# A change to a kernel

A Trainium2 kernel in Tile. Each change is traced through the code before it is run; then its result is given, and at the end why.

## The inputs

From the reference program:

~~~python
D_MODEL = 1024
BATCH = 1
SEQ = 128
DEPTH = 1
DEC_BATCH = 1
DEC_SEQ = 2048
PAST_LEN = 128
GRID_W = 64
EPS = 1e-6
A_WIDTH = D_MODEL // 2
A_HEADS = 4
A_DV = A_WIDTH // A_HEADS
A_KWIDTH = A_WIDTH // 2
A_DK = A_KWIDTH // A_HEADS
A_RANK = 16
A_TAU = 16.0
A_CHUNK = 64
B_WIDTH = D_MODEL // 4
B_KSIZE = 31
C_WIDTH = D_MODEL // 4
C_HEADS = 4
C_HEAD_DIM = C_WIDTH // C_HEADS
C_CHUNK = 128
MIX_WIDTH = A_WIDTH + B_WIDTH + C_WIDTH
D_FF = 4 * D_MODEL
N_MOD = 6
IN_SPLITS = (
    A_KWIDTH,
    2 * A_KWIDTH,
    2 * A_KWIDTH + A_WIDTH,
    2 * A_KWIDTH + 2 * A_WIDTH,
    2 * A_KWIDTH + 2 * A_WIDTH + 2 * A_RANK,
    2 * A_KWIDTH + 2 * A_WIDTH + 2 * A_RANK + 2 * B_WIDTH,
)
IN_WIDTH = 2 * A_KWIDTH + 2 * A_WIDTH + 2 * A_RANK + 2 * B_WIDTH + 2 * C_WIDTH
kernel_name = "hybrid_gla_conformer_gmlp_diffusion_step"
_drawn_inputs = setup_inputs
def setup_inputs(seed: int = 0) -> dict:
    key = jax.random.key(seed)
    ks = jax.random.split(key, 32)
    f32 = jnp.float32
    L = DEPTH
    def nrm(k, shape, scale):
        return jax.random.normal(k, shape, f32) * scale
    return {
        "x_prompt": nrm(ks[0], (BATCH, SEQ, D_MODEL), 1.0),
        "x_sample": nrm(ks[1], (DEC_BATCH, DEC_SEQ, D_MODEL), 1.0),
        "c": nrm(ks[2], (DEC_BATCH, D_MODEL), 1.0),
        "state_gla": nrm(ks[3], (DEC_BATCH, DEPTH, 2, A_HEADS, A_DK, A_DV), 1.0),
        "c_ctx": nrm(ks[4], (D_MODEL,), 1.0),
        "w_mod": nrm(ks[5], (L, D_MODEL, N_MOD * D_MODEL), 0.5 * D_MODEL ** -0.5),
        "b_mod": nrm(ks[6], (L, N_MOD * D_MODEL), 0.05),
        "norm1_g": 1.0 + nrm(ks[7], (L, D_MODEL), 0.05),
        "w_in": nrm(ks[8], (L, D_MODEL, IN_WIDTH), D_MODEL ** -0.5),
        "w_a_gate": nrm(ks[9], (L, 2, A_RANK, A_KWIDTH), A_RANK ** -0.5),
        "b_a_gate": nrm(ks[10], (L, 2, A_KWIDTH), 0.5),
        "a_norm_g": 1.0 + nrm(ks[11], (L, A_DV), 0.05),
        "w_dw": nrm(ks[12], (L, B_KSIZE, 1, B_WIDTH), B_KSIZE ** -0.5),
        "b_ln_g": 1.0 + nrm(ks[13], (L, B_WIDTH), 0.05),
        "b_ln_b": nrm(ks[14], (L, B_WIDTH), 0.05),
        "c_ln_g": 1.0 + nrm(ks[15], (L, C_WIDTH), 0.05),
        "c_ln_b": nrm(ks[16], (L, C_WIDTH), 0.05),
        "w_s": nrm(ks[17], (L, C_HEADS, C_CHUNK, C_CHUNK), C_CHUNK ** -0.5),
        "b_s": 1.0 + nrm(ks[18], (L, C_HEADS, C_CHUNK), 0.1),
        "w_out": nrm(ks[19], (L, MIX_WIDTH, D_MODEL), MIX_WIDTH ** -0.5),
        "norm2_g": 1.0 + nrm(ks[20], (L, D_MODEL), 0.05),
        "w_ff1": nrm(ks[21], (L, D_MODEL, D_FF), D_MODEL ** -0.5),
        "w_ff2": nrm(ks[22], (L, D_FF, D_MODEL), D_FF ** -0.5),
        "final_g": 1.0 + nrm(ks[23], (D_MODEL,), 0.05),
    }
def setup_inputs(seed=0):
    import zlib
    import numpy as np
    out = dict(_drawn_inputs(seed))
    spreads = {}
    factors = {'state_gla': 8.0,
     'a_norm_g': 6.779,
     'b_ln_g': 8.0,
     'b_ln_b': 8.0,
     'c_ln_g': 8.0,
     'c_ln_b': 8.0,
     'b_s': 5.139,
     'norm2_g': 4.658}
    for name, (base, spread) in spreads.items():
        noise = np.random.default_rng([zlib.crc32(name.encode()), seed]).standard_normal(out[name].shape)
        drawn = base * np.exp(spread * noise) if base else spread * noise
        out[name] = __import__('jax').numpy.asarray(drawn.astype(out[name].dtype))
    for name, factor in factors.items():
        out[name] = (out[name] * factor).astype(out[name].dtype)
    return out
~~~

## The kernel

This version passes the check below. Parts that the changes do not touch are left out, as marked.

~~~python
import itertools
from contextlib import ExitStack
import concourse.bass as bass
import concourse.tile as tile
from concourse import mybir
from concourse.masks import make_identity
from concourse._compat import with_exitstack
F32 = mybir.dt.float32
F32R = mybir.dt.float32r
U32 = mybir.dt.uint32
AF = mybir.ActivationFunctionType
ALU = mybir.AluOpType
# ... lines 13 to 15 left out
P = 128
D = 1024
KD = D // P
NT = 17
NTOK = NT * P
H = 4
DK = 64
DV = 128
CH = 64
W_CONV = 31
# ... lines 26 to 28 left out
EPS = 1e-6
# ... lines 30 to 42 left out
):
    nc = tc.nc
    V, S, G, T = nc.vector, nc.scalar, nc.gpsimd, nc.tensor
    ld = nc.sync
    st = nc.gpsimd
# ... lines 48 to 51 left out
    def act(out, in_, func, scale=1.0, bias=0.0, **kw):
        S.activation(out=out, in_=in_, func=func, scale=scale, bias=bias, **kw)
    def stt(out, in0, scalar, in1, op0, op1):
        V.scalar_tensor_tensor(out=out, in0=in0, scalar=scalar, in1=in1, op0=op0, op1=op1)
    dram = ctx.enter_context(tc.tile_pool(name="dram", bufs=1, space=DRAM))
    hT_d = [dram.tile([P, 2, KD, P], F32R, name=f"hT_d{t}") for t in range(NT)]
    qd_d = [dram.tile([P, 512], F32, name=f"qd_d{t}") for t in range(NT)]
    oi_d = [dram.tile([P, 512], F32, name=f"oi_d{t}") for t in range(NT)]
    ss_d = [dram.tile([P, 512], F32, name=f"ss_d{n}") for n in range(2 * NT)]
    mix_d = [dram.tile([P, KD, P], F32, name=f"mix_d{t}") for t in range(NT)]
    x1_d = [dram.tile([P, D], F32, name=f"x1_d{t}") for t in range(NT)]
    mod_d = dram.tile([2, 4096], F32, name="mod_d")
    h2_d = [dram.tile([P, 2, KD, P], F32R, name=f"h2_d{t}") for t in range(NT)]
    const = ctx.enter_context(tc.tile_pool(name="const", bufs=1))
    ident = const.tile([P, P], F32, name="ident")
    make_identity(nc, ident)
    dec = const.tile([P, NT, H, 2], F32, name="dec")
# ... lines 69 to 72 left out
    def raw():
        return rawp.tile([P, D], F32, tag="raw", name="raw", bufs=3)
    def xp_tile():
        return rawp.tile([P, 1536], F32, tag="xp", name="xp", bufs=3)
    def cacc():
        return rawp.tile([P, D], F32, tag="cacc", name="cacc", bufs=1)
    def zbank():
# ... lines 80 to 85 stand in the diff
    def gelu2(out, ps, tmp):
        act(tmp, ps, AF.Square)
        stt(tmp, tmp, GELU_A, ps, ALU.add, ALU.mult)
        act(tmp, tmp, AF.Tanh, scale=GELU_S)
        stt(out, tmp, 1.0, ps, ALU.add, ALU.mult)
    def fm_cols(pool, vec, n, name):
        t_ = pool.tile([P, n], F32, name=name)
        ld.dma_start(out=t_, in_=vec.rearrange("(k p) -> p k", p=P), allow_slow_non_contiguous=True)
        return t_
    def split(hi, lo, src):
# ... lines 96 to 104 stand in the diff
        sb = p1.enter_context(tc.tile_pool(name="sb1", bufs=2))
        cs = cp.tile([16, P], F32, name="cs")
        ld.dma_start(out=cs[0:8], in_=c_ctx.rearrange("(k p) -> k p", p=P))
        ld.dma_start(out=cs[8:16], in_=c[0].rearrange("(k p) -> k p", p=P))
        sg0 = cp.tile([16, P], F32, name="sg0")
        first = S.activation(out=sg0, in_=cs, func=AF.Tanh, scale=0.5)
        with tc.issue_after(first.ins):
            S.preload_act_table_set("natural_log_exp_and_others")
# ... lines 113 to 119 stand in the diff
            xt = xp_tile()[:, 0:D]
            ld.dma_start(out=xt, in_=x_rows(t))
            xn = xp_tile()[:, 0:D]
            ssq = sb.tile([P, 1], F32, name="ssq", bufs=4)
            act(xn, xt, AF.Square, accum_out=ssq)
            rstd_of(ssq, ssq, D)
            V.tensor_scalar(xn, xt, ssq, None, op0=ALU.mult)
            return xn
        xn0 = prep_load(0)
        bm = cp.tile([2, 2 * D], F32, name="bm")
        ld.dma_start(out=bm, in_=b_mod[0:1, 0:2 * D].broadcast_to([2, 2 * D]))
        g1 = fm_cols(cp, norm1_g[0], KD, "g1")
        pm = [zbank() for _ in range(4)]
        for k in range(KD):
            for hf_ in range(2):
# ... lines 135 to 148 stand in the diff
        V.tensor_copy(out=sh1, in_=pcv[:, 0])
        for cd in range(2):
            stt(s1[:, cd, :], pcv[:, 1, cd, :], 1.0, g1, ALU.add, ALU.mult)
        wh, wl = [], []
        rlr = cp.tile([P, KD, 32], F32, name="rlr")
        ld.dma_start(out=rlr, in_=w_in[0, :, C_LR:C_LR + 32].rearrange("(k p) n -> p k n", p=P))
# ... lines 155 to 165 left out
        wg = cp.tile([P, H, 2, DK], F32R, name="wg")
        wgf = sb.tile([P, H, 2, DK], F32, name="la")
# ... lines 168 to 175 left out
        wgh = sb.tile([P, H, 2, DK], F32R, name="la")
        S.copy(out=wgh, in_=wgf)
        V.tensor_tensor(out=wg, in0=wgf, in1=wgh.bitcast(F32), op=ALU.subtract)
        S.copy(out=wg[0:64], in_=wgh[0:64].bitcast(F32))
        S.copy(out=wg[96:97], in_=wgh[96:97].bitcast(F32))
        tri = [cp.tile([P, P], F32, name=f"tri{z}") for z in range(2)]
        msk = [cp.tile([P, H, CH], F32, name=f"msk{z}") for z in range(2)]
# ... lines 183 to 192 left out
        NB = 2
        lrT = [cp.tile([P, P], F32R, name=f"lrT{i}") for i in range(NB)]
        atm = [[cp.tile([P, H, CH], F32, name=f"atm{z}{i}") for i in range(NB)] for z in range(2)]
        abd = [cp.tile([P, H, P], F32, name=f"abd{i}") for i in range(NB)]
# ... lines 197 to 201 left out
        oneh = cp.tile([P, 2, 2], F32, name="oneh")
# ... lines 203 to 206 left out
        def mod_half(b, half):
            c0 = 2 * D + b * 512
            if half == 0:
                macc[0] = cacc().rearrange("p (c n) -> p c n", c=2)
            acc = macc[0]
            for kq in range(2):
                k0 = half * 4 + kq * 2
                wm = raw().rearrange("p (k n) -> p k n", k=2)
                ld.dma_start(out=wm, in_=w_mod[0, k0 * P:(k0 + 2) * P, c0:c0 + 512]
                             .rearrange("(k p) n -> p k n", p=P))
                for kk in range(2):
                    k = k0 + kk
                    for cd in range(2):
                        if k == 0:
                            V.tensor_scalar(acc[:, cd, :], wm[:, kk, :], sc[:, cd, k:k + 1], None, op0=ALU.mult)
                        else:
                            stt(acc[:, cd, :], wm[:, kk, :], sc[:, cd, k:k + 1], acc[:, cd, :], ALU.mult, ALU.add)
# ... lines 224 to 230 stand in the diff
                st.dma_start(out=mod_d[:, b * 512:(b + 1) * 512], in_=br)
        def new_ss():
            return sb.tile([P, 512], F32, name="ss", bufs=4)
        s_cur = new_ss()
# ... lines 235 to 348 stand in the diff
                    hs = slice(h * P, (h + 1) * P)
                    stt(nxt[0:64, hs], s_cur[0:64, hs], dec[0:64, t, h, cc:cc + 1], pd[0:64, hs], ALU.mult, ALU.add)
                if n == 0:
                    ctx_b = sb.tile([P, 512], F32, name="ctxb", bufs=1)
                    S.copy(out=ctx_b[64:128, :], in_=pd[64:128, :])
# ... lines 354 to 356 left out
                if n == 1:
                    for h in range(H):
                        hs = slice(h * P, (h + 1) * P)
# ... lines 360 to 367 left out
                    s_cur = new_ss()
                    ld.dma_start(out=s_cur[0:64, :].rearrange("k (h v) -> k h v", h=H),
                                 in_=state_gla[0, 0, 0].rearrange("h k v -> k h v"))
                elif n == 2 * NT - 1:
                    ld.dma_start(out=s_cur[64:128, :].rearrange("k (h v) -> k h v", h=H),
                                 in_=state_gla[0, 0, 1].rearrange("h k v -> k h v"))
                    st.dma_start(out=ss_d[n], in_=s_cur)
# ... lines 375 to 389 stand in the diff
        cp = p2.enter_context(tc.tile_pool(name="cp2", bufs=1))
        sb = p2.enter_context(tc.tile_pool(name="sb2", bufs=2))
        wh, wl, gh, gl = [], [], [], []
        for k in range(KD):
            rw = raw()
# ... lines 395 to 408 left out
        ang = fm_cols(cp, a_norm_g[0], 1, "ang")
        blg = fm_cols(const, b_ln_g[0], 2, "blg")
        blb = fm_cols(const, b_ln_b[0], 2, "blb")
        clg = fm_cols(cp, c_ln_g[0], 2, "clg")
        for v_ in (ang, blg, blb, clg):
            V.tensor_scalar(v_, v_, 0.5, None, op0=ALU.mult)
        wdr = cp.tile([W_CONV, 256], F32, name="wdr")
        ld.dma_start(out=wdr, in_=w_dw[0, :, 0, :])
# ... lines 417 to 430 stand in the diff
        bsr = cp.tile([1, H, P], F32, name="bsr")
        ld.dma_start(out=bsr, in_=b_s[0:1])
        one1 = cp.tile([1, 64], F32, name="one1")
        V.memset(one1, 1.0)
        tcn = cp.tile([P, 2, P], F32, name="tcn")
# ... lines 436 to 443 stand in the diff
            V.bn_stats(bst, in_)
            mv = const.tile([P, 3], F32, name="mv", bufs=2)
            V.bn_aggr(mv[:, 0:2], bst)
            rstd_of(mv[:, 1:2], mv[:, 1:2], 1, eps)
            stt(mv[:, 2:3], mv[:, 0:1], -1.0, mv[:, 1:2], ALU.mult, ALU.mult)
            act(out, in_, AF.Identity, scale=mv[:, 1:2], bias=mv[:, 2:3])
        class Conv:
# ... lines 451 to 459 left out
            def put(self, t, src):
                r = self.tiles.index(t) * P // self.rw
                n = P // self.rw
                for ct in range(2):
                    S.copy(out=self.xp[:, ct, r:r + n, PAD:PAD + self.rw],
                           in_=src[:, ct * P:(ct + 1) * P].rearrange("p (r w) -> p r w", r=n))
            def steps(self):
                nt = len(self.tiles) * P
                self.acc = cacc().rearrange("p (c n) -> p c n", c=2)
                def tap(ct, w):
                    o_ = self.acc[:, ct, 0:nt].rearrange("p (r w) -> p r w", r=self.nr)
                    i_ = self.xp[:, ct, :, w:w + self.rw]
                    if w == 0:
                        V.tensor_scalar(o_, i_, wd[:, ct, 0:1], None, op0=ALU.mult)
# ... lines 474 to 490 stand in the diff
                        p_ = pc[:, ct * P:(ct + 1) * P]
                        act(th[:, ct, :], p_, AF.Tanh, scale=blg[:, ct:ct + 1], bias=blb[:, ct:ct + 1])
# ... lines 493 to 503 stand in the diff
                if f is None:
                    return
                f()
        cgroups = [[0], [13, 14, 15, 16], [9, 10, 11, 12], [5, 6, 7, 8], [3, 4], [1, 2]]
        order = [0] + list(range(NT - 1, 0, -1))
# ... lines 509 to 564 stand in the diff
                        for h in range(H):
                            hs = slice(h * P, (h + 1) * P)
# ... lines 567 to 596 stand in the diff
    CF = 2
    WB = 14
    wp = ctx.enter_context(tc.tile_pool(name="wp3", bufs=1))
    hp = ctx.enter_context(tc.tile_pool(name="hp", bufs=1))
# ... lines 601 to 606 left out
        return sb.tile([P, D], dt, tag="ex", name="ex", bufs=2)
    def h2_block():
        return [hp.tile([P, KD, BLK], F32R, tag=f"h2{a}", name=f"h2{a}", bufs=3) for a in range(2)]
    def g2row(dst, cd):
        ld.dma_start(out=dst, in_=mod_d[cd:cd + 1, 3 * D:4 * D].broadcast_to([P, D]))
    h2 = {}
    with ExitStack() as p3:
        sb = p3.enter_context(tc.tile_pool(name="sb3", bufs=2))
        wh, wl = [], []
# ... lines 616 to 623 left out
        g1r = ytile()
        ld.dma_start(out=g1r, in_=mod_d[1:2, 0:D].broadcast_to([P, D]))
        g2 = fm_cols(sb, norm2_g[0], KD, "g2")
        sh2 = sb.tile([P, 2, KD], F32, name="sh2", bufs=1)
        s2 = sb.tile([P, 2, KD], F32, name="s2", bufs=1)
        for cd in range(2):
            ld.dma_start(out=sh2[:, cd, :], in_=mod_d[cd, D:2 * D].rearrange("(k p) -> p k", p=P),
                         allow_slow_non_contiguous=True)
# ... lines 632 to 637 stand in the diff
                if t == 0:
                    g1r = ytile()
                    ld.dma_start(out=g1r, in_=mod_d[0:1, 0:D].broadcast_to([P, D]))
                if grp is GA and j < 8:
                    run(pending, 20 if j < 7 else 1000)
                mt = ytile()
                ld.dma_start(out=mt, in_=mix_d[t].rearrange("p k t -> p (k t)"))
                mh, ml = xtile(F32R), xtile(F32R)
                split(mh, ml, mt)
# ... lines 647 to 686 stand in the diff
        if rows["cd"] != cd:
            rows["g2"] = cacc()
            g2row(rows["g2"], cd)
            rows["cd"] = cd
        x1 = raw()
        ld.dma_start(out=x1, in_=x1_d[t])
        V.tensor_tensor(out=y, in0=y, in1=rows["g2"], op=ALU.mult)
        V.tensor_tensor(out=x1, in0=x1, in1=y, op=ALU.add)
        ssq = sb.tile([P, 1], F32, name="ssq4", bufs=4)
        act(y, x1, AF.Square, accum_out=ssq)
        rstd_of(ssq, ssq, D)
        stt(y, x1, ssq, fgr, ALU.mult, ALU.mult)
        st.dma_start(out=y_rows(t), in_=y)
    rows = {"cd": None, "g2": None}
    fgr = sb.tile([P, D], F32, name="fgr", bufs=1)
    ld.dma_start(out=fgr, in_=final_g.unsqueeze(0).broadcast_to([P, D]))
# ... lines 703 to 712 left out
            rl = sb.tile([P, BLK], F32, name="rl", bufs=2)
# ... lines 714 to 737 left out
    for gi, grp in enumerate((GA, GB)):
# ... lines 739 to 770 left out
def kernel(**inputs):
# ... lines 772 to 778 left out
    for name in _INS:
        a = _np.ascontiguousarray(inputs[name])
        arrays[f"in_{name}_dram"] = a
        args.append(nc.dram_tensor(f"in_{name}_dram", a.shape, _mybir.dt.from_np(a.dtype), kind="ExternalInput").ap())
    for i, (shape, dtype) in enumerate(_OUTS):
        dt = _mybir.dt.from_np(_np.dtype(dtype))
        args.append(nc.dram_tensor(f"out_{i}_dram", shape, dt, kind="ExternalOutput").ap())
# ... lines 786 to 789 left out
~~~

## The check

Each version is built for the chip and then run in the instruction-level simulator with its race detector on. The run must end, and the outputs must be finite and agree with the reference within bounds. A version can fail by a data race, a semaphore race, a deadlock, NaN or inf, wrong values, a read of memory that it has not written, or a refusal by the build. The simulator fills memory that was never written with NaN and refuses most reads of bytes that still belong to an earlier tile. Tile gives a tile its slot at its first write; tiles of one tag take their slots in the order in which the code first writes them, while other ready work may be reordered; a deadlock over slots is found when the kernel is built. The race detector takes semaphore waits and drains, with what follows from them, as order. Queue order serves between TensorE's matmuls and transposes, except in the row-tile case below; on another engine it does not order a compute instruction's write after an earlier compute instruction's read, whatever the distance. It also counts as data races, when nothing orders them, two engines on one PSUM bank and 32-partition quadrant, reads included; two matmuls from different row tiles of one tiling mode into one bank and quadrant; and two Pool instructions in which different Q7 cores both read or both write the same 16 partitions, the cores being counted from each operand's start partition. A wait on an engine's compute instruction covers its earlier compute instructions. Most reads of SBUF or PSUM bytes last written under another tensor's name are refused, padding included.

## Change 1, to the kernel above

~~~diff
--- before.py
+++ after.py
@@ -80,6 +80,29 @@
         return psp.tile([P, 512], F32, tag="z", name="z", bufs=4)
     def gbank():
         return psp.tile([P, 512], F32, tag="g", name="g", bufs=4)
+    def mm(out, lhsT, rhs, start=True, stop=True):
+        tc.keep_in_program_order(T.matmul(out, lhsT, rhs, start=start, stop=stop))
+    def tr(out, in_, idn=None):
+        tc.keep_in_program_order(T.transpose(out, in_, ident if idn is None else idn))
+    def mm_units(cols, lhs, rhs, done):
+        box = []
+        def unit(k):
+            if k == 0:
+                box.append(zbank())
+            lh, ll = lhs(k)
+            rh, rl = rhs(k)
+            mm3(box[0][:, 0:cols], lh, ll, rh, rl, k == 0, k == KD - 1)
+            if k == KD - 1:
+                done(box[0])
+        return [lambda k=k: unit(k) for k in range(KD)]
+    def weave(units, items):
+        items = sorted(items, key=lambda it: it[0])
+        for i, u in enumerate(units):
+            while items and items[0][0] <= i:
+                items.pop(0)[1]()
+            u()
+        for _, f in items:
+            f()
     def rstd_of(out, ss, n, eps=EPS):
         V.tensor_scalar(out, ss, 1.0 / n, eps, op0=ALU.mult, op1=ALU.add)
         G.tensor_tensor(out=out, in0=out, in1=mhalf[:, 0:out.shape[-1]], op=ALU.pow)
@@ -96,9 +119,9 @@
         S.copy(out=hi, in_=src)
         V.tensor_tensor(out=lo, in0=src, in1=hi.bitcast(F32), op=ALU.subtract)
     def mm3(ps, lh, ll, rh, rl, first, last):
-        T.matmul(ps, lh, rh, start=first, stop=False)
-        T.matmul(ps, lh, rl, start=False, stop=False)
-        T.matmul(ps, ll, rh, start=False, stop=last)
+        mm(ps, lh, rh, first, False)
+        mm(ps, lh, rl, False, False)
+        mm(ps, ll, rh, False, last)
     with ExitStack() as p1:
         wp = p1.enter_context(tc.tile_pool(name="wp1", bufs=1))
         cp = p1.enter_context(tc.tile_pool(name="cp1", bufs=1))
@@ -113,7 +136,7 @@
         V.tensor_scalar(sg0, sg0, 0.5, 0.5, op0=ALU.mult, op1=ALU.add)
         V.tensor_tensor(out=sg0, in0=sg0, in1=cs, op=ALU.mult)
         pc = gbank()
-        T.transpose(pc[:, 0:16], sg0, ident[0:16, 0:16])
+        tr(pc[:, 0:16], sg0, ident[0:16, 0:16])
         sc = cp.tile([P, 2, KD], F32, name="sc")
         V.tensor_copy(out=sc.rearrange("p c k -> p (c k)"), in_=pc[:, 0:16])
         def prep_load(t):
@@ -135,14 +158,13 @@
                 wm = raw()
                 ld.dma_start(out=wm, in_=w_mod[0, k * P:(k + 1) * P, hf_ * D:(hf_ + 1) * D])
                 for q in range(2):
-                    T.matmul(pm[2 * hf_ + q][0:2, :], sc[:, :, k], wm[:, q * 512:(q + 1) * 512],
-                             start=k == 0, stop=k == KD - 1)
+                    mm(pm[2 * hf_ + q][0:2, :], sc[:, :, k], wm[:, q * 512:(q + 1) * 512], k == 0, k == KD - 1)
         for q in range(4):
             V.tensor_tensor(out=bm[:, q * 512:(q + 1) * 512], in0=pm[q][0:2, :], in1=bm[:, q * 512:(q + 1) * 512],
                             op=ALU.add)
         pc = gbank()
         for o in range(16):
-            T.transpose(pc[:, 2 * o:2 * o + 2], bm[:, o * P:(o + 1) * P], ident[0:2, 0:2])
+            tr(pc[:, 2 * o:2 * o + 2], bm[:, o * P:(o + 1) * P], ident[0:2, 0:2])
         sh1 = cp.tile([P, 2, KD], F32, name="sh1")
         s1 = cp.tile([P, 2, KD], F32, name="s1")
         pcv = pc[:, 0:32].rearrange("p (a k c) -> p a c k", a=2, c=2)
@@ -224,7 +246,7 @@
             if half == 1:
                 pr = gbank()
                 for cd in range(2):
-                    T.matmul(pr[0:2, :], oneh[:, cd, :], acc[:, cd, :], start=cd == 0, stop=cd == 1)
+                    mm(pr[0:2, :], oneh[:, cd, :], acc[:, cd, :], cd == 0, cd == 1)
                 br = sb.tile([2, 512], F32, name="br", bufs=1)
                 ld.dma_start(out=br, in_=b_mod[0:1, c0:c0 + 512].broadcast_to([2, 512]))
                 V.tensor_tensor(out=br, in0=pr[0:2, :], in1=br, op=ALU.add)
@@ -235,114 +257,122 @@
         V.memset(s_cur[0:64, :], 0.0)
         s_prev = None
         ctx_b = None
-        def prep(t, xn):
+        def prep(t, xn, pos):
             cd = 0 if t == 0 else 1
             hf = sb.tile([P, KD, P], F32, name="hf", bufs=1)
             hT = sb.tile([P, 2, KD, P], F32R, name="hT", bufs=3)
-            for kh in range(2):
+            def half(kh):
                 pt = gbank()
                 for kk in range(4):
                     k = kh * 4 + kk
-                    T.transpose(pt[:, kk * P:(kk + 1) * P], xn[:, k * P:(k + 1) * P], ident)
+                    tr(pt[:, kk * P:(kk + 1) * P], xn[:, k * P:(k + 1) * P])
                 for kk in range(4):
                     k = kh * 4 + kk
                     act(hf[:, k, :], pt[:, kk * P:(kk + 1) * P], AF.Identity, scale=s1[:, cd, k:k + 1],
                         bias=sh1[:, cd, k:k + 1])
                 ks = slice(kh * 4, kh * 4 + 4)
                 split(hT[:, 0, ks], hT[:, 1, ks], hf[:, ks])
-            st.dma_start(out=hT_d[t], in_=hT)
-            return hT
-        hT_next = prep(0, xn0)
-        for t in range(NT):
-            hT = hT_next
-            if t + 1 < NT:
-                hT_next = prep(t + 1, prep_load(t + 1))
+                if kh == 1:
+                    st.dma_start(out=hT_d[t], in_=hT)
+            return hT, [(pos[0], lambda: half(0)), (pos[1], lambda: half(1))]
+        def gla1(t):
             i = t % NB
-            pz = zbank()
-            for k in range(KD):
-                mm3(pz, hT[:, 0, k], hT[:, 1, k], wh[k][:, 0:512], wl[k][:, 0:512], k == 0, k == KD - 1)
-            qk = sb.tile([P, 2, H, 2, DK], F32, name="qk", bufs=1)
-            for a in range(2):
-                src = pz[:, a * 256:(a + 1) * 256].rearrange("p (h k) -> p h k", h=H).unsqueeze(2) \
-                    .broadcast_to([P, H, 2, DK])
-                if a == 0:
-                    S.mul(qk[:, 0], src, DK ** -0.5)
-                else:
-                    S.copy(out=qk[:, 1], in_=src)
-            plr = [zbank() for _ in range(2)]
-            for half in range(2):
-                w0 = 512 + half * 272
-                for k in range(KD):
-                    mm3(plr[half][:, 0:272], hT[:, 0, k], hT[:, 1, k], wh[k][:, w0:w0 + 272], wl[k][:, w0:w0 + 272],
-                        k == 0, k == KD - 1)
+            hT = hTs.pop(t)
+            w = {}
+            def lhs(k):
+                return hT[:, 0, k], hT[:, 1, k]
+            def cols(c0, n):
+                return lambda k: (wh[k][:, c0:c0 + n], wl[k][:, c0:c0 + n])
             lr = sb.tile([P, 32], F32, name="lr")
             v_sb = sb.tile([P, 512], F32, name="v_sb", bufs=2)
-            for half in range(2):
-                V.tensor_copy(out=lr[:, half * 16:(half + 1) * 16], in_=plr[half][:, 256:272])
-                S.copy(out=v_sb[:, half * 256:(half + 1) * 256], in_=plr[half][:, 0:256])
-            pt = gbank()
-            T.transpose(pt[0:32, 0:P], lr, ident)
-            lt = lrT[i]
-            S.copy(out=lt[0:32, :], in_=pt[0:32, 0:P])
-            V.tensor_tensor(out=lt[32:64, :], in0=pt[0:32, 0:P], in1=lt[0:32, :].bitcast(F32), op=ALU.subtract)
-            S.copy(out=lt[64:96, :], in_=lt[0:32, :].bitcast(F32))
-            pl = gbank()
-            T.matmul(pl, lt[0:98, :], wg[0:98].rearrange("p h z k -> p (h z k)"), start=True, stop=True)
-            la = sb.tile([P, H, 2, DK], F32, name="la")
-            laf = la.rearrange("p h z k -> p (h z k)")
-            act(laf, pl, AF.Abs)
-            act(laf, laf, AF.Exp, scale=-1.0)
-            act(laf, laf, AF.Ln, bias=1.0)
-            stt(laf, pl, 0.0, laf, ALU.min, ALU.subtract)
-            pb = gbank()
-            pbv = pb.rearrange("p (h t) -> p h t", h=H)
-            for h in range(H):
+            def v_done(half):
+                def f(pz):
+                    V.tensor_copy(out=lr[:, half * 16:(half + 1) * 16], in_=pz[:, 256:272])
+                    S.copy(out=v_sb[:, half * 256:(half + 1) * 256], in_=pz[:, 0:256])
+                return f
+            def qk_done(pz):
+                qk = w["qk"] = sb.tile([P, 2, H, 2, DK], F32, name="qk", bufs=1)
+                for a in (1, 0):
+                    src = pz[:, a * 256:(a + 1) * 256].rearrange("p (h k) -> p h k", h=H).unsqueeze(2)                         .broadcast_to([P, H, 2, DK])
+                    if a == 0:
+                        S.mul(qk[:, 0], src, DK ** -0.5)
+                    else:
+                        S.copy(out=qk[:, 1], in_=src)
+            units = mm_units(272, lhs, cols(512, 272), v_done(0)) + mm_units(272, lhs, cols(784, 272), v_done(1))                 + mm_units(512, lhs, cols(0, 512), qk_done)
+            def lr_t():
+                pt = gbank()
+                tr(pt[0:32, 0:P], lr)
+                lt = lrT[i]
+                S.copy(out=lt[0:32, :], in_=pt[0:32, 0:P])
+                V.tensor_tensor(out=lt[32:64, :], in0=pt[0:32, 0:P], in1=lt[0:32, :].bitcast(F32), op=ALU.subtract)
+                S.copy(out=lt[64:96, :], in_=lt[0:32, :].bitcast(F32))
+            def logits():
+                pl = gbank()
+                mm(pl, lrT[i][0:98, :], wg[0:98].rearrange("p h z k -> p (h z k)"))
+                la = w["la"] = sb.tile([P, H, 2, DK], F32, name="la")
+                laf = la.rearrange("p h z k -> p (h z k)")
+                act(laf, pl, AF.Abs)
+                act(laf, laf, AF.Exp, scale=-1.0)
+                act(laf, laf, AF.Ln, bias=1.0)
+                stt(laf, pl, 0.0, laf, ALU.min, ALU.subtract)
+            def cumsum():
+                la = w["la"]
+                pb = gbank()
+                pbv = pb.rearrange("p (h t) -> p h t", h=H)
+                for h in range(H):
+                    for z in range(2):
+                        mm(pbv[z * 64:(z + 1) * 64, h, :], la[:, h, z, :], tri[z])
+                qd = w["qd"] = sb.tile([P, H, P], F32, name="qd", bufs=2)
+                kd = w["kd"] = sb.tile([P, H, P], F32, name="kd", bufs=2)
+                ke = w["ke"] = sb.tile([P, H, P], F32, name="ke", bufs=1)
+                bl = sb.tile([P, H, 2], F32, name="bl")
+                pbc = pb.rearrange("p (h c t) -> p h c t", h=H, c=2)
+                V.tensor_copy(out=bl[0:64], in_=pbc[0:64, :, :, CH - 1])
+                V.tensor_copy(out=bl[64:128], in_=pbc[64:128, :, :, 0])
+                act(kd, pbv, AF.Exp, scale=-1.0)
+                act(qd, pbv, AF.Exp)
+                V.tensor_tensor(out=ke.rearrange("p h (c t) -> p (h c) t", c=2),
+                                in0=bl.rearrange("p h c -> p (h c)").unsqueeze(2).broadcast_to([P, 8, CH]),
+                                in1=pb.rearrange("p (a t) -> p a t", a=8), op=ALU.subtract)
+                act(dec[:, t], bl, AF.Exp)
+                act(ke, ke, AF.Exp)
+            def decayed():
+                pq = [gbank().rearrange("p (h t) -> p h t", h=H) for _ in range(2)]
+                for a in (1, 0):
+                    for h in range(H):
+                        tr(pq[a][:, h, :], w["qk"][:, a, h].rearrange("p z k -> p (z k)"))
+                qd, kd, ke = w["qd"], w["kd"], w["ke"]
+                V.tensor_tensor(out=kd, in0=kd, in1=pq[1], op=ALU.mult)
+                V.tensor_tensor(out=ke, in0=ke, in1=pq[1], op=ALU.mult)
+                V.tensor_tensor(out=qd, in0=qd, in1=pq[0], op=ALU.mult)
+                st.dma_start(out=qd_d[t], in_=qd.rearrange("p h t -> p (h t)"))
+            def attn():
+                qd, kd = w["qd"], w["kd"]
                 for z in range(2):
-                    T.matmul(pbv[z * 64:(z + 1) * 64, h, :], la[:, h, z, :], tri[z], start=True, stop=True)
-            qd = sb.tile([P, H, P], F32, name="qd", bufs=2)
-            kd = sb.tile([P, H, P], F32, name="kd", bufs=2)
-            ke = sb.tile([P, H, P], F32, name="ke", bufs=1)
-            bl = sb.tile([P, H, 2], F32, name="bl")
-            pbc = pb.rearrange("p (h c t) -> p h c t", h=H, c=2)
-            V.tensor_copy(out=bl[0:64], in_=pbc[0:64, :, :, CH - 1])
-            V.tensor_copy(out=bl[64:128], in_=pbc[64:128, :, :, 0])
-            act(kd, pbv, AF.Exp, scale=-1.0)
-            act(qd, pbv, AF.Exp)
-            V.tensor_tensor(out=ke.rearrange("p h (c t) -> p (h c) t", c=2),
-                            in0=bl.rearrange("p h c -> p (h c)").unsqueeze(2).broadcast_to([P, 8, CH]),
-                            in1=pb.rearrange("p (a t) -> p a t", a=8), op=ALU.subtract)
-            act(dec[:, t], bl, AF.Exp)
-            act(ke, ke, AF.Exp)
-            pq = [gbank().rearrange("p (h t) -> p h t", h=H) for _ in range(2)]
-            for a in (1, 0):
-                for h in range(H):
-                    T.transpose(pq[a][:, h, :], qk[:, a, h].rearrange("p z k -> p (z k)"), ident)
-            V.tensor_tensor(out=kd, in0=kd, in1=pq[1], op=ALU.mult)
-            V.tensor_tensor(out=qd, in0=qd, in1=pq[0], op=ALU.mult)
-            V.tensor_tensor(out=ke, in0=ke, in1=pq[1], op=ALU.mult)
-            st.dma_start(out=qd_d[t], in_=qd.rearrange("p h t -> p (h t)"))
-            for z in range(2):
-                pa = gbank().rearrange("p (h t) -> p h t", t=CH)
-                zz = slice(z * 64, (z + 1) * 64)
-                for h in range(H):
-                    for cc in range(2):
-                        cs_ = slice(cc * CH, (cc + 1) * CH)
-                        T.matmul(pa[cs_, h, :], kd[zz, h, cs_], qd[zz, h, cs_], start=True, stop=True)
-                V.copy_predicated(atm[z][i], msk[z].bitcast(U32), pa[:, 0:H, :])
-            for cc in range(2):
-                cs_ = slice(cc * CH, (cc + 1) * CH)
-                G.tensor_tensor(out=abd[i][cs_, :, cs_], in0=atm[0][i][cs_], in1=atm[1][i][cs_], op=ALU.add)
-            pk = gbank()
-            for h in range(H):
-                T.transpose(pk[:, h * P:(h + 1) * P], ke[:, h, :], ident)
-            kT = sb.tile([P, 512], F32, name="kT", bufs=1)
-            S.copy(out=kT, in_=pk)
-            for cc in range(2):
+                    pa = gbank().rearrange("p (h t) -> p h t", t=CH)
+                    zz = slice(z * 64, (z + 1) * 64)
+                    for h in range(H):
+                        for cc in range(2):
+                            cs_ = slice(cc * CH, (cc + 1) * CH)
+                            mm(pa[cs_, h, :], kd[zz, h, cs_], qd[zz, h, cs_])
+                    V.copy_predicated(atm[z][i], msk[z].bitcast(U32), pa[:, 0:H, :])
+                for cc in range(2):
+                    cs_ = slice(cc * CH, (cc + 1) * CH)
+                    G.tensor_tensor(out=abd[i][cs_, :, cs_], in0=atm[0][i][cs_], in1=atm[1][i][cs_], op=ALU.add)
+            def ke_t():
+                pk = gbank()
+                for h in range(H):
+                    tr(pk[:, h * P:(h + 1) * P], w["ke"][:, h, :])
+                kT = w["kT"] = sb.tile([P, 512], F32, name="kT", bufs=1)
+                S.copy(out=kT, in_=pk)
+            def state(cc):
+                nonlocal s_cur, s_prev, ctx_b
+                kT = w["kT"]
                 cs_ = slice(cc * CH, (cc + 1) * CH)
                 pd = gbank()
                 for h in range(H):
                     hs = slice(h * P, (h + 1) * P)
-                    T.matmul(pd[:, hs], kT[cs_, hs], v_sb[cs_, hs], start=True, stop=True)
+                    mm(pd[:, hs], kT[cs_, hs], v_sb[cs_, hs])
                 n = 2 * t + cc
                 nxt = new_ss()
                 for h in range(H):
@@ -375,15 +405,33 @@
                 else:
                     s_prev = s_cur
                     s_cur = nxt
-            po = gbank()
-            for h in range(H):
-                T.matmul(po[:, h * DV:(h + 1) * DV], abd[i][:, h, :], v_sb[:, h * DV:(h + 1) * DV],
-                         start=True, stop=True)
-            oi = sb.tile([P, 512], F32, name="oi", bufs=1)
-            S.copy(out=oi, in_=po)
-            st.dma_start(out=oi_d[t], in_=oi)
-            if t >= 1:
-                mod_half((t - 1) // 2, (t - 1) % 2)
+            def intra():
+                po = gbank()
+                for h in range(H):
+                    mm(po[:, h * DV:(h + 1) * DV], abd[i][:, h, :], v_sb[:, h * DV:(h + 1) * DV])
+                oi = sb.tile([P, 512], F32, name="oi", bufs=1)
+                S.copy(out=oi, in_=po)
+                st.dma_start(out=oi_d[t], in_=oi)
+                if t >= 1:
+                    mod_half((t - 1) // 2, (t - 1) % 2)
+            early = [(18, lr_t), (21, logits)]
+            late = [(0, cumsum), (2, decayed), (10, attn), (13, ke_t), (17, lambda: state(0)),
+                    (19, lambda: state(1)), (22, intra)]
+            return units, early, late
+        hTs = {}
+        hTs[0], first = prep(0, xn0, (0, 0))
+        for _, f in first:
+            f()
+        late = []
+        for t in range(NT):
+            pre = []
+            if t + 1 < NT:
+                hTs[t + 1], pre = prep(t + 1, prep_load(t + 1), (5, 8))
+            units, early, nxt_late = gla1(t)
+            weave(units, late + pre + early)
+            late = nxt_late
+        for _, f in late:
+            f()
     with ExitStack() as p2:
         wa = p2.enter_context(tc.tile_pool(name="wp2a", bufs=1))
         wb = p2.enter_context(tc.tile_pool(name="wp2b", bufs=1))
@@ -417,14 +465,14 @@
         wd = const.tile([P, 2, W_CONV], F32, name="wd")
         for ct in range(2):
             pt = gbank()
-            T.transpose(pt[:, 0:W_CONV], wdr[:, ct * P:(ct + 1) * P], ident[0:W_CONV, 0:W_CONV])
+            tr(pt[:, 0:W_CONV], wdr[:, ct * P:(ct + 1) * P], ident[0:W_CONV, 0:W_CONV])
             V.tensor_scalar(wd[:, ct, :], pt[:, 0:W_CONV], 0.5, None, op0=ALU.mult)
         wsr = sb.tile([P, H, P], F32, name="sg")
         ld.dma_start(out=wsr, in_=w_s[0].rearrange("h p q -> p h q"))
         wsT = cp.tile([P, H, P], F32, name="wsT")
         pt = gbank()
         for h in range(H):
-            T.transpose(pt[:, h * P:(h + 1) * P], wsr[:, h, :], ident)
+            tr(pt[:, h * P:(h + 1) * P], wsr[:, h, :])
         V.tensor_copy(out=wsT.rearrange("p h q -> p (h q)"), in_=pt)
         cbr = sb.tile([P, 256], F32, name="cbr", bufs=1)
         ld.dma_start(out=cbr, in_=c_ln_b[0:1, :].broadcast_to([P, 256]))
@@ -436,8 +484,8 @@
         pt = gbank()
         for h in range(H):
             o_ = pt[(h % 2) * 64:(h % 2 + 1) * 64, (h // 2) * P:(h // 2 + 1) * P]
-            T.matmul(o_, cbr[:, h * 64:(h + 1) * 64], wsT[:, h, :], start=True, stop=False)
-            T.matmul(o_, one1, bsr[:, h, :], start=False, stop=True)
+            mm(o_, cbr[:, h * 64:(h + 1) * 64], wsT[:, h, :], True, False)
+            mm(o_, one1, bsr[:, h, :], False, True)
         V.tensor_scalar(tcn.rearrange("p a b -> p (a b)"), pt[:, 0:256], 0.5, None, op0=ALU.mult)
         def normalize(out, in_, eps):
             bst = const.tile([P, 6], F32, name="bst", bufs=2)
@@ -474,17 +522,21 @@
                     else:
                         stt(o_, i_, wd[:, ct, w:w + 1], o_, ALU.mult, ALU.add)
                 def norm(j):
-                    t = self.tiles[j]
                     js = slice(j * P, (j + 1) * P)
                     pc = gbank()
                     for ct in range(2):
-                        T.transpose(pc[:, ct * P:(ct + 1) * P], self.acc[:, ct, js], ident)
+                        tr(pc[:, ct * P:(ct + 1) * P], self.acc[:, ct, js])
                     tmp = raw()
                     yb = tmp[:, 0:256]
                     normalize(yb, pc[:, 0:256], EPS)
+                    self.tmp[j] = tmp
+                def silu(j):
+                    t = self.tiles[j]
+                    tmp = self.tmp[j]
+                    yb = tmp[:, 0:256]
                     pc = gbank()
                     for ct in range(2):
-                        T.transpose(pc[:, ct * P:(ct + 1) * P], yb[:, ct * P:(ct + 1) * P], ident)
+                        tr(pc[:, ct * P:(ct + 1) * P], yb[:, ct * P:(ct + 1) * P])
                     ob = tmp[:, 256:512].rearrange("p (c n) -> p c n", c=2)
                     th = tmp[:, 512:768].rearrange("p (c n) -> p c n", c=2)
                     for ct in range(2):
@@ -493,11 +545,17 @@
                         act(ob[:, ct, :], p_, AF.Identity, scale=blg[:, ct:ct + 1], bias=blb[:, ct:ct + 1])
                     stt(ob, th, 1.0, ob, ALU.add, ALU.mult)
                     st.dma_start(out=mix_d[t][:, 4:6, :], in_=ob)
+                self.tmp = {}
                 for w in range(W_CONV):
                     for ct in range(2):
                         yield lambda ct=ct, w=w: tap(ct, w)
+                for _ in range(3):
+                    yield lambda: None
                 for j in range(len(self.tiles)):
                     yield lambda j=j: norm(j)
+                    for _ in range(3):
+                        yield lambda: None
+                    yield lambda j=j: silu(j)
         def run(steps, n):
             for _ in range(n):
                 f = next(steps, None)
@@ -509,56 +567,38 @@
         conv = None
         pending = iter(())
         r_next = None
-        for t in order:
+        def attn2(t):
+            nonlocal conv
             hT = sb.tile([P, 2, KD, P], F32R, name="hT2", bufs=3)
             st.dma_start(out=hT, in_=hT_d[t])
-            if conv is None or t not in conv.tiles:
-                conv = Conv([g for g in cgroups if t in g][0])
-            pz = zbank()
-            for k in range(KD):
-                mm3(pz, hT[:, 0, k], hT[:, 1, k], wh[k][:, 0:512], wl[k][:, 0:512], k == 0, k == KD - 1)
-            ag = sb.tile([P, 256], F32, name="ag")
-            act(ag, pz[:, 256:512], AF.Tanh, scale=0.5)
-            stt(ag, ag, 1.0, pz[:, 0:256], ALU.add, ALU.mult)
-            pt = gbank()
-            for ct in range(2):
-                T.transpose(pt[:, ct * P:(ct + 1) * P], ag[:, ct * P:(ct + 1) * P], ident)
-            conv.put(t, pt)
-            run(pending, 6)
-            pz = zbank()
-            for k in range(KD):
-                mm3(pz, hT[:, 0, k], hT[:, 1, k], wh[k][:, 512:1024], wl[k][:, 512:1024], k == 0, k == KD - 1)
-            uv = sb.tile([P, 512], F32, name="uv")
-            gelu2(uv, pz, uv)
-            normalize(uv[:, 256:512], uv[:, 256:512], 4 * EPS)
-            pg = gbank()
-            for h in range(H):
-                T.matmul(pg[(h % 2) * 64:(h % 2 + 1) * 64, (h // 2) * P:(h // 2 + 1) * P],
-                         uv[:, 256 + h * 64:256 + (h + 1) * 64], wsT[:, h, :], start=True, stop=True)
-            pu = gbank()
-            for ct in range(2):
-                T.transpose(pu[:, ct * P:(ct + 1) * P], uv[:, ct * P:(ct + 1) * P], ident)
-            oc = sb.tile([P, 2, P], F32, name="oc")
-            for ct in range(2):
-                stt(oc[:, ct, :], pg[:, ct * P:(ct + 1) * P], clg[:, ct:ct + 1], tcn[:, ct, :], ALU.mult, ALU.add)
-            V.tensor_tensor(out=oc, in0=oc, in1=pu[:, 0:256].rearrange("p (c n) -> p c n", c=2), op=ALU.mult)
-            st.dma_start(out=mix_d[t][:, 6:8, :], in_=oc)
-            run(pending, 6)
-            pz = zbank()
-            for k in range(KD):
-                mm3(pz, hT[:, 0, k], hT[:, 1, k], gh[k], gl[k], k == 0, k == KD - 1)
+            w = {}
+            def lhs(k):
+                return hT[:, 0, k], hT[:, 1, k]
             sg = sb.tile([P, 512], F32, name="sg")
-            act(sg, pz, AF.Tanh, scale=0.5)
-            stt(sg, sg, 1.0, pz, ALU.add, ALU.mult)
+            def g_done(pz):
+                act(sg, pz, AF.Tanh, scale=0.5)
+                stt(sg, sg, 1.0, pz, ALU.add, ALU.mult)
+            def uv_done(pz):
+                uv = w["uv"] = sb.tile([P, 512], F32, name="uv")
+                gelu2(uv, pz, uv)
+                normalize(uv[:, 256:512], uv[:, 256:512], 4 * EPS)
+            def glu_done(pz):
+                ag = w["ag"] = sb.tile([P, 256], F32, name="ag")
+                act(ag, pz[:, 256:512], AF.Tanh, scale=0.5)
+                stt(ag, ag, 1.0, pz[:, 0:256], ALU.add, ALU.mult)
+            units = mm_units(512, lhs, lambda k: (gh[k], gl[k]), g_done)                 + mm_units(512, lhs, lambda k: (wh[k][:, 512:1024], wl[k][:, 512:1024]), uv_done)                 + mm_units(512, lhs, lambda k: (wh[k][:, 0:512], wl[k][:, 0:512]), glu_done)
             qd = sb.tile([P, H, P], F32, name="qd2")
             ld.dma_start(out=qd.rearrange("p h t -> p (h t)"), in_=qd_d[t])
             oi = sb.tile([P, 512], F32, name="oi2")
             ld.dma_start(out=oi, in_=oi_d[t])
-            po = gbank()
+            rs = {}
             for cc in (1, 0):
+                rs[cc] = sb.tile([P, 512], F32, name="r", bufs=4)
+                ld.dma_start(out=rs[cc], in_=ss_d[2 * t + cc])
+            def scan(cc):
+                nonlocal r_next
                 n = 2 * t + cc
-                r = sb.tile([P, 512], F32, name="r", bufs=4)
-                ld.dma_start(out=r, in_=ss_d[n])
+                r = rs[cc]
                 if t > 0:
                     if r_next is not None:
                         tn, cn = (n + 1) // 2, (n + 1) % 2
@@ -567,30 +607,68 @@
                             stt(r[64:128, hs], r_next[64:128, hs], dec[64:128, tn, h, cn:cn + 1], r[64:128, hs],
                                 ALU.mult, ALU.add)
                     r_next = r
+                if "po" not in w:
+                    w["po"] = gbank()
                 cs_ = slice(cc * CH, (cc + 1) * CH)
                 for h in range(H):
                     hs = slice(h * P, (h + 1) * P)
-                    T.matmul(po[cs_, hs], qd[:, h, cs_], r[:, hs], start=True, stop=True)
-            V.tensor_tensor(out=oi, in0=oi, in1=po, op=ALU.add)
-            osq = sb.tile([P, 512], F32, name="osq", bufs=1)
-            s4 = sb.tile([P, H], F32, name="s4")
-            for h in range(H):
-                hs = slice(h * P, (h + 1) * P)
-                act(osq[:, hs], oi[:, hs], AF.Square, accum_out=s4[:, h:h + 1])
-            rstd_of(s4, s4, DV)
-            for h in range(H):
-                hs = slice(h * P, (h + 1) * P)
-                S.mul(osq[:, hs], oi[:, hs], s4[:, h:h + 1])
-            V.tensor_tensor(out=oi, in0=osq, in1=sg, op=ALU.mult)
-            pt = gbank()
-            for h in range(H):
-                T.transpose(pt[:, h * P:(h + 1) * P], oi[:, h * P:(h + 1) * P], ident)
-            oa = sb.tile([P, 512], F32, name="oa", bufs=1)
-            S.mul(oa, pt, ang[:, 0:1])
-            st.dma_start(out=mix_d[t][:, 0:4, :], in_=oa.rearrange("p (h t) -> p h t", h=H))
-            run(pending, 6)
-            if t == conv.tiles[0]:
-                pending = itertools.chain(pending, conv.steps())
+                    mm(w["po"][cs_, hs], qd[:, h, cs_], r[:, hs])
+            def o_norm():
+                scan(1)
+                scan(0)
+                V.tensor_tensor(out=oi, in0=oi, in1=w["po"], op=ALU.add)
+                osq = sb.tile([P, 512], F32, name="osq", bufs=1)
+                s4 = sb.tile([P, H], F32, name="s4")
+                for h in range(H):
+                    hs = slice(h * P, (h + 1) * P)
+                    act(osq[:, hs], oi[:, hs], AF.Square, accum_out=s4[:, h:h + 1])
+                rstd_of(s4, s4, DV)
+                for h in range(H):
+                    hs = slice(h * P, (h + 1) * P)
+                    S.mul(osq[:, hs], oi[:, hs], s4[:, h:h + 1])
+                w["on"] = osq
+            def o_gate():
+                V.tensor_tensor(out=oi, in0=w["on"], in1=sg, op=ALU.mult)
+            def o_t():
+                pt = gbank()
+                for h in range(H):
+                    tr(pt[:, h * P:(h + 1) * P], oi[:, h * P:(h + 1) * P])
+                oa = sb.tile([P, 512], F32, name="oa", bufs=1)
+                S.mul(oa, pt, ang[:, 0:1])
+                st.dma_start(out=mix_d[t][:, 0:4, :], in_=oa.rearrange("p (h t) -> p h t", h=H))
+            def gate():
+                uv = w["uv"]
+                pg = gbank()
+                for h in range(H):
+                    mm(pg[(h % 2) * 64:(h % 2 + 1) * 64, (h // 2) * P:(h // 2 + 1) * P],
+                       uv[:, 256 + h * 64:256 + (h + 1) * 64], wsT[:, h, :])
+                pu = gbank()
+                for ct in range(2):
+                    tr(pu[:, ct * P:(ct + 1) * P], uv[:, ct * P:(ct + 1) * P])
+                oc = sb.tile([P, 2, P], F32, name="oc")
+                for ct in range(2):
+                    stt(oc[:, ct, :], pg[:, ct * P:(ct + 1) * P], clg[:, ct:ct + 1], tcn[:, ct, :],
+                        ALU.mult, ALU.add)
+                V.tensor_tensor(out=oc, in0=oc, in1=pu[:, 0:256].rearrange("p (c n) -> p c n", c=2), op=ALU.mult)
+                st.dma_start(out=mix_d[t][:, 6:8, :], in_=oc)
+            def conv_in():
+                nonlocal conv, pending
+                if conv is None or t not in conv.tiles:
+                    conv = Conv([g for g in cgroups if t in g][0])
+                pt = gbank()
+                for ct in range(2):
+                    tr(pt[:, ct * P:(ct + 1) * P], w["ag"][:, ct * P:(ct + 1) * P])
+                conv.put(t, pt)
+                if t == conv.tiles[0]:
+                    pending = itertools.chain(pending, conv.steps())
+            return units, [(3, o_norm), (9, o_gate), (18, o_t)], [(0, gate), (3, conv_in)]
+        late = []
+        for t in order:
+            units, early, nxt_late = attn2(t)
+            weave(units, late + early + [(p_, lambda: run(pending, 1)) for p_ in range(0, 24)])
+            late = nxt_late
+        for _, f in late:
+            f()
     GA, GB = list(range(16, 7, -1)), list(range(7, -1, -1))
     BLK = 3 * P
     NF = DFF // P
@@ -632,6 +710,7 @@
             ld.dma_start(out=s2[:, cd, :], in_=mod_d[cd, 2 * D:3 * D].rearrange("(k p) -> p k", p=P),
                          allow_slow_non_contiguous=True)
             stt(s2[:, cd, :], s2[:, cd, :], 1.0, g2, ALU.add, ALU.mult)
+        late3, hs2 = [], {}
         for grp in (GA, GB):
             for j, t in enumerate(grp):
                 cd = 0 if t == 0 else 1
@@ -647,40 +726,51 @@
                 x1 = ytile()
                 ld.dma_start(out=x1, in_=x_rows(t))
                 tmp = ytile()
+                def done(half, tmp=tmp, x1=x1, g1r=g1r, t=t):
+                    def f(pz):
+                        fs = slice(half * 512, (half + 1) * 512)
+                        V.tensor_tensor(out=tmp[:, fs], in0=pz, in1=g1r[:, fs], op=ALU.mult)
+                        V.tensor_tensor(out=x1[:, fs], in0=tmp[:, fs], in1=x1[:, fs], op=ALU.add)
+                        if half == 1:
+                            st.dma_start(out=x1_d[t], in_=x1)
+                            ssq = sb.tile([P, 1], F32, name="ssq3", bufs=2)
+                            act(tmp, x1, AF.Square, accum_out=ssq)
+                            rstd_of(ssq, ssq, D)
+                            V.tensor_scalar(tmp, x1, ssq, None, op0=ALU.mult)
+                    return f
+                units = []
                 for half in range(2):
                     fs = slice(half * 512, (half + 1) * 512)
-                    pz = zbank()
-                    for k in range(KD):
-                        ks = slice(k * P, (k + 1) * P)
-                        mm3(pz, mh[:, ks], ml[:, ks], wh[k][:, fs], wl[k][:, fs], k == 0, k == KD - 1)
-                    V.tensor_tensor(out=tmp[:, fs], in0=pz, in1=g1r[:, fs], op=ALU.mult)
-                    V.tensor_tensor(out=x1[:, fs], in0=tmp[:, fs], in1=x1[:, fs], op=ALU.add)
-                st.dma_start(out=x1_d[t], in_=x1)
-                ssq = sb.tile([P, 1], F32, name="ssq3", bufs=2)
-                act(tmp, x1, AF.Square, accum_out=ssq)
-                rstd_of(ssq, ssq, D)
-                V.tensor_scalar(tmp, x1, ssq, None, op0=ALU.mult)
-                hf = tmp.rearrange("p (k t) -> p k t", k=KD)
-                for kq in range(2):
+                    units += mm_units(512, lambda k: (mh[:, k * P:(k + 1) * P], ml[:, k * P:(k + 1) * P]),
+                                      lambda k, fs=fs: (wh[k][:, fs], wl[k][:, fs]), done(half))
+                def h2_half(kq, tmp=tmp, t=t, j=j, grp=grp, cd=cd):
                     pt = gbank()
                     for kk in range(4):
                         k = kq * 4 + kk
-                        T.transpose(pt[:, kk * P:(kk + 1) * P], tmp[:, k * P:(k + 1) * P], ident)
+                        tr(pt[:, kk * P:(kk + 1) * P], tmp[:, k * P:(k + 1) * P])
+                    hf = tmp.rearrange("p (k t) -> p k t", k=KD)
                     for kk in range(4):
                         k = kq * 4 + kk
                         act(hf[:, k, :], pt[:, kk * P:(kk + 1) * P], AF.Identity, scale=s2[:, cd, k:k + 1],
                             bias=sh2[:, cd, k:k + 1])
-                if grp is GA:
-                    if j % 3 == 0:
-                        h2[0, j // 3] = h2_block()
-                    b_ = h2[0, j // 3]
-                    js = slice(j % 3 * P, (j % 3 + 1) * P)
-                    split(b_[0][:, :, js], b_[1][:, :, js], hf)
-                else:
-                    hs2 = [raw().bitcast(F32R).rearrange("p (k t) -> p k t", k=KD) for _ in range(2)]
-                    split(hs2[0], hs2[1], hf)
-                    for a in range(2):
-                        st.dma_start(out=h2_d[t][:, a], in_=hs2[a])
+                    ks = slice(kq * 4, kq * 4 + 4)
+                    if grp is GA:
+                        if j % 3 == 0 and kq == 0:
+                            h2[0, j // 3] = h2_block()
+                        b_ = h2[0, j // 3]
+                        js = slice(j % 3 * P, (j % 3 + 1) * P)
+                        split(b_[0][:, ks, js], b_[1][:, ks, js], hf[:, ks])
+                    else:
+                        if kq == 0:
+                            hs2[t] = [raw().bitcast(F32R).rearrange("p (k t) -> p k t", k=KD) for _ in range(2)]
+                        split(hs2[t][0][:, ks], hs2[t][1][:, ks], hf[:, ks])
+                        if kq == 1:
+                            for a in range(2):
+                                st.dma_start(out=h2_d[t][:, a], in_=hs2[t][a])
+                weave(units, late3)
+                late3 = [(9, lambda f=h2_half: f(0)), (12, lambda f=h2_half: f(1))]
+        for _, f in late3:
+            f()
     sb = ctx.enter_context(tc.tile_pool(name="sb4", bufs=2))
     def epilogue(t, y):
         cd = 0 if t == 0 else 1
~~~

### Trace

1. Hunks in order.
 - Helpers: `mm`, `tr` wrap TensorE calls in `tc.keep_in_program_order`; `mm_units` makes 8 closures over one z bank; `weave` interleaves items.
 - `mm3` and the setup transposes go through the wrappers.
 - `prep` becomes two halves; the GLA body becomes `gla1` with units, early and late items (tags qk, la, qd, kd, ke, kT, v_sb, ss; z and g banks).
 - Conv: `norm` splits into `norm` and `silu`, joined by `self.tmp[j]` (tag raw), plus empty steps.
 - Phase 2: `attn2`, with g, uv, glu projections in that order, late `gate` and `conv_in`, and one conv step per unit.
 - Phase 3: `done(half)`, and `h2_half` delayed into the next tile (ytile, raw, h2 blocks).

2. Python scopes. `nonlocal s_cur, s_prev, ctx_b` and `nonlocal conv, pending` name variables of the enclosing kernel function, all assigned there. `hTs` is assigned after `def gla1` but before its first call. `sb`, `wh` and `wl` are rebound per phase. Phase 1 late items run in `for _, f in late: f()` inside `p1`, phase 2's inside `p2`, and `late3` inside `p3`. Conv steps surviving into phase 3 use `wd`, `blg`, `blb`, `const`, `raw`, `gbank`, none of them in `p2`. Phase 3's unit lambdas read `mh` late, but `weave(units, late3)` runs in the same trip; `h2_half` and `done` bind their values as defaults.

3. Phase 1, first trip t=0. `hTs[0]` is filled by both halves at once. Late is empty; pre is (5, 8). Units 0-7 end in `v_done(0)`, 8-15 in `v_done(1)`, 16-23 in `qk_done`. `lr_t` at 18 follows unit 15, so both `lr` halves are written. `logits` at 21 follows `lr_t`. Next weave: `cumsum` at 0 reads `la`, `decayed` at 2 reads qk(0), written in unit 23 of the previous weave. Every read has its writer earlier in the code.

4. Are single-buffer tags overrun in a middle trip? In weave 8, late items belong to tile 7. qk(7) is read at 2 and qk(8) written in unit 23. ke(7) is written at 0 and read at 13; kT(7) is written at 13 and read at 17 and 19. v_sb(7) is read at 17-22 while v_sb(8) takes the second slot at unit 7; v_sb(9) comes at unit 7 of weave 9, after the last read of v_sb(7). la(7) dies at 0. `hf` is filled at 5 and 8 for tile 9 only. hT(8) and hT(9) fit three slots. `lrT`, `atm`, `abd` alternate on `t % NB`: abd[1] of tile 7 is read at 22 and next written in weave 10. All close.

5. Can fixed TensorE order with four g slots form a cycle? The largest simultaneous need by design is `pq[0]`, `pq[1]` in `decayed`; their consumers are VectorE multiplies into tiles already written. `pb` feeds qd, kd and ke, whose old tiles were read by earlier TensorE or DMA work, and bl, whose old tiles were read by earlier VectorE and ScalarE work. No consumer of a g bank waits for a later matmul. An open z accumulation spans other items, but these write g banks, never the open z bank. The zero region of a first matmul is the bank and quadrants it writes, as the Trainium skill's PSUM page says, so no transpose clears the open group. Three z allocations per tile fit four slots, each freed by its `done`.

6. Row tiles. `mm(pa[cs_, h, :], kd[zz, h, cs_], ...)` uses rows 0-63 for z=0 and 64-127 for z=1, with `pa` allocated inside the z loop. `pd` is allocated per `state(cc)`. No bank receives two row tiles without a consumer between them. In `cumsum`, both z use all rows and different output quadrants.

7. State recurrence. `state(0)` then `state(1)` run in order for each tile, and tile t+1's only in the next weave, so `s_cur` advances as before. `dec[:, t]` is written in `cumsum` before `state`. Last trip: tile 16's late items are flushed, including `mod_half(7, 1)`, so `mod_d` is complete before phase 3.

8. Phase 2 order. sg(t) is written in unit 7, `o_norm` runs at 3, `o_gate` at 9 reads sg and osq, `o_t` runs at 18. uv(t) from unit 15 is read at 0 of the next weave, and ag(t) from unit 23 at 3; both have two slots. Tag r: the previous tile's rs[0] lives as `r_next` until the new `scan(1)`, plus two new tiles, so three of four slots. For t=0 `if t > 0` keeps `r_next` None, as does the removed code. `po` gets cc=1 then cc=0 within one item.

9. Does the conv backlog still drain before its reads? A group of n tiles has 62 + 3 + 5n steps. Group [0]: 70, from weave 1, ending in weave 4. Group 13-16: 85, from weave 5, 21+24+24+16, ending in weave 8. Group 9-12: weaves 9-12. Group 5-8: appended in weave 13 at position 3, ending in weave 16. Group [3,4] then gets 8 of its 75 steps there; group [1,2] is appended in the final flush. Left: 67 + 75 = 142. Phase 3 runs 20 for j=0..6, 140, then 1000 at j=7 takes the last 2. GA reads mix_d 16..8, all written in phase 2; GB starts after j=7. This closes.

10. xp slots. In weave 16, group 5-8 is live until its 85th step, group [3,4] is live, and `Conv` for [1,2] is created at position 3: three of `bufs=3`. The removed code, with 18 steps per tile, also held three there. At phase 3 entry two remain. `cacc` is taken at each generator's first step, after the previous group's last norm, so one slot serves.

11. raw across `norm` and `silu`. `silu(j)` follows `norm(j)` with three empty steps between, so one raw tile is live at a time from Conv; `self.tmp = {}` precedes the first yield. `yb` is written in `norm`; `ob` and `th` take other columns, written before `stt` reads them.

12. Phase 3. `tmp` of tile t is complete at unit 15. `h2_half(0)` at 9 of the next weave transposes columns 0-511 and then overwrites exactly those; half 1 touches 512-1023. In-place use is sound. The GA tail (t=8) goes into h2[0,2] during GB's first weave with `grp` bound as GA. In GB, hs2[t] uses two raw tiles, with the stores after kq=1.

13. ytile depth is in lines left out. tmp(t+1) is first written at unit 7, before tmp(t) is freed at 12. Suppose only g1r, tmp(t), x1(t+1) occupy three slots: the VectorE write waits, yet the next eight matmuls use a second z bank and the transposes at 9 and 12 need only tmp(t) and g banks, so tmp(t) frees. No TensorE instruction up to there needs tmp(t+1). The printed lines show no cycle.

14. Weighing. No fault was met. The riskiest new access is the delayed `h2_half` on a held `tmp`; its closing line is `late3 = [(9, ...f(0)), (12, ...f(1))]`, with z banks free to let TensorE pass. Remaining doubt lies in the unseen `xtile` and `ytile` depths and in the build's slot search under fixed TensorE order. A pass is expected; a slot deadlock would be the next likeliest result.

Verdict before the run: it passes the check (chance of passing: 85 in 100).

### Result

The version passed the check.

## Why change 1 passed

A near version read memory that it had not written, or went out of bounds:

~~~text
RuntimeError: Attempt to read data for sbuf tensor sg_4706 (id: 462) accessed memory that's potentially conflicting with
  - hf_4015 (line 262, id: 370)
~~~

From that version to this one:

~~~diff
--- before.py
+++ after.py
@@ -627,5 +627,7 @@
                     hs = slice(h * P, (h + 1) * P)
                     S.mul(osq[:, hs], oi[:, hs], s4[:, h:h + 1])
-                V.tensor_tensor(out=oi, in0=osq, in1=sg, op=ALU.mult)
+                w["on"] = osq
+            def o_gate():
+                V.tensor_tensor(out=oi, in0=w["on"], in1=sg, op=ALU.mult)
             def o_t():
                 pt = gbank()
@@ -660,5 +662,5 @@
                 if t == conv.tiles[0]:
                     pending = itertools.chain(pending, conv.steps())
-            return units, [(3, o_norm), (18, o_t)], [(0, gate), (3, conv_in)]
+            return units, [(3, o_norm), (9, o_gate), (18, o_t)], [(0, gate), (3, conv_in)]
         late = []
         for t in order:
~~~

In `attn2` the g projection comes first: `mm_units(512, lhs, lambda k: (gh[k], gl[k]), g_done)` calls `g_done`, the only writer of this tile's `sg`, in unit 7. `weave` runs an item at position p before unit p. The place most easily broken is therefore the multiply by `sg`. Here it stands in `o_gate` at position 9, after units 7 and 8, and `o_norm` at 3 does not read `sg`: it ends by putting `osq` in `w["on"]`. `o_t` at 18 then transposes a finished `oi`.

The near version kept `V.tensor_tensor(out=oi, in0=osq, in1=sg, op=ALU.mult)` inside `o_norm` at 3, four units before `g_done`. Its message names a read of `sg_4706` over bytes of `hf_4015`. `hf` is phase 1's tile, so `sg` had not been written under its own name; likely this is the first `attn2` tile's `sg`.

The deciding rule comes from the check and the message: for most reads, this multiply's read of `sg` among them, bytes must be written under the tile's name before the code reads them. Tile orders a read after the writes traced before it, and cannot supply a write traced later.

On a chip. No chip run of this version is shown, and a pass in the simulator leaves that open.

The trace in hindsight. The forecast was right. Step 8 decided it: `sg` written in unit 7, `o_norm` at 3, `o_gate` at 9.

Step 10 is false in "group 5-8 is live until its 85th step": only `tap` reads `self.xp`, so the last read is step 62, reached in weave 15 (21+24+17). At position 3 of weave 16 two xp tiles are live, not three.

Step 13 is false in "the next eight matmuls": eight units of `mm3` are 24 matmuls.

Step 13 also rested on a supposed `ytile` depth in left-out lines. The pass settles the doubts about `xtile` and `ytile` depth and about a slot deadlock under fixed TensorE order. Step 14 called the delayed `h2_half` riskiest; the near run puts a shown risk at `sg`.

To carry over. When a straight-line body is cut into closures placed by position among matmul units, compare each closure's position with the unit whose `done` writes every tile it reads. Of the units in its own weave, an item at p sees only those below p, so a read of a result finished in unit 7 of the same weave needs position 8 or later.
